# A change to a kernel

A Trainium2 kernel in Tile. Each change is traced through the code before it is run; then its result is given, and at the end why.

## The inputs

From the reference program:

~~~python
D_MODEL = 1024
BATCH = 1
SEQ = 2048
DEPTH = 2
N_MIXERS = 2
EPS = 1e-6
SSM_EXPAND = 2
SSM_D_INNER = SSM_EXPAND * D_MODEL
SSM_HEAD_DIM = 64
SSM_HEADS = SSM_D_INNER // SSM_HEAD_DIM
SSM_GROUPS = 8
SSM_HEADS_PER_GROUP = SSM_HEADS // SSM_GROUPS
SSM_STATE = 128
SSM_CONV = 4
SSM_CHUNK = 128
SSM_BC_DIM = SSM_GROUPS * SSM_STATE
SSM_CONV_DIM = SSM_D_INNER + 2 * SSM_BC_DIM
SSM_IN_DIM = SSM_D_INNER + SSM_CONV_DIM + SSM_HEADS
ATT_HEAD_DIM = 64
ATT_Q_HEADS = D_MODEL // ATT_HEAD_DIM
ATT_KV_HEADS = 4
ATT_GQA = ATT_Q_HEADS // ATT_KV_HEADS
ATT_WIDTH = ATT_Q_HEADS * ATT_HEAD_DIM
ATT_KV_WIDTH = ATT_KV_HEADS * ATT_HEAD_DIM
ATT_IN_DIM = 2 * ATT_WIDTH + 2 * ATT_KV_WIDTH
WINDOW = 128
ATT_BLOCK = 128
ROPE_THETA = 500000.0
ROPE_DIM = ATT_HEAD_DIM // 4
N_SSM_LAYERS = (DEPTH + 1) // 2
N_ATT_LAYERS = DEPTH // 2
kernel_name = "hybrid_ssd_swa_sink_trunk"
_drawn_inputs = setup_inputs
def setup_inputs(seed: int = 0) -> dict:
    key = jax.random.key(seed)
    ks = jax.random.split(key, 16)
    f32 = jnp.float32
    nS, nA = N_SSM_LAYERS, N_ATT_LAYERS
    x = jax.random.normal(ks[0], (BATCH, SEQ, D_MODEL), f32)
    positions = jnp.broadcast_to(jnp.arange(SEQ, dtype=jnp.int32), (BATCH, SEQ))
    pre_norm = 1.0 + 0.1 * jax.random.normal(ks[1], (DEPTH, D_MODEL), f32)
    post_norm = 1.0 + 0.1 * jax.random.normal(ks[2], (DEPTH, D_MODEL), f32)
    ssm_w_in = jax.random.normal(ks[3], (nS, D_MODEL, SSM_IN_DIM), f32) * D_MODEL ** -0.5
    ssm_conv_w = jax.random.normal(ks[4], (nS, SSM_CONV, SSM_CONV_DIM), f32) * SSM_CONV ** -0.5
    ssm_conv_b = 0.02 * jax.random.normal(ks[5], (nS, SSM_CONV_DIM), f32)
    dt0 = jnp.exp(jax.random.uniform(ks[6], (nS, SSM_HEADS), f32)
                  * (np.log(0.1) - np.log(0.001)) + np.log(0.001)).astype(f32)
    ssm_dt_bias = dt0 + jnp.log(-jnp.expm1(-dt0))
    ssm_a_log = jnp.log(jax.random.uniform(ks[7], (nS, SSM_HEADS), f32, 1.0, 16.0))
    ssm_d = 1.0 + 0.1 * jax.random.normal(ks[8], (nS, SSM_HEADS), f32)
    ssm_gate_norm = 1.0 + 0.1 * jax.random.normal(ks[9], (nS, SSM_D_INNER), f32)
    ssm_w_out = jax.random.normal(ks[10], (nS, SSM_D_INNER, D_MODEL), f32) * SSM_D_INNER ** -0.5
    att_w_in = jax.random.normal(ks[11], (nA, D_MODEL, ATT_IN_DIM), f32) * D_MODEL ** -0.5
    att_sinks = 0.5 * jax.random.normal(ks[12], (nA, ATT_Q_HEADS), f32)
    att_w_out = jax.random.normal(ks[13], (nA, ATT_WIDTH, D_MODEL), f32) * ATT_WIDTH ** -0.5
    return {"x": x, "positions": positions, "pre_norm": pre_norm, "post_norm": post_norm,
            "ssm_w_in": ssm_w_in, "ssm_conv_w": ssm_conv_w, "ssm_conv_b": ssm_conv_b,
            "ssm_dt_bias": ssm_dt_bias, "ssm_a_log": ssm_a_log, "ssm_d": ssm_d,
            "ssm_gate_norm": ssm_gate_norm, "ssm_w_out": ssm_w_out,
            "att_w_in": att_w_in, "att_sinks": att_sinks, "att_w_out": att_w_out}
def setup_inputs(seed=0):
    import zlib
    import numpy as np
    out = dict(_drawn_inputs(seed))
    spreads = {}
    factors = {'att_sinks': 8.0}
    for name, (base, spread) in spreads.items():
        noise = np.random.default_rng([zlib.crc32(name.encode()), seed]).standard_normal(out[name].shape)
        drawn = base * np.exp(spread * noise) if base else spread * noise
        out[name] = __import__('jax').numpy.asarray(drawn.astype(out[name].dtype))
    for name, factor in factors.items():
        out[name] = (out[name] * factor).astype(out[name].dtype)
    return out
~~~

## The kernel

This version passes the check below. Parts that the changes do not touch are left out, as marked.

~~~python
import math
from contextlib import ExitStack
import numpy as np
import concourse.bass as bass
import concourse.tile as tile
from concourse import mybir
from concourse._compat import with_exitstack
from concourse.masks import make_identity
F32 = mybir.dt.float32
F32R = mybir.dt.float32r
I32 = mybir.dt.int32
U32 = mybir.dt.uint32
AF = mybir.ActivationFunctionType
ALU = mybir.AluOpType
AX = mybir.AxisListType
PSUM = bass.MemoryType.PSUM
DRAM = bass.MemoryType.DRAM
P = 128
T = 2048
D = 1024
KD = D // P
DI = 2048
NG = 8
NH = 32
BLK = 512
EPS = 1e-6
XOFF = DI
BOFF = 2 * DI
COFF = 2 * DI + 1024
DTOFF = 2 * DI + 2048
QW = 1024
KVW = 256
AIN = 2560
def drain(g):
    for _ in g:
        pass
def interleave(main, cost, side, n_side):
    done, at = 0, 0.0
    for w in main:
        at += w
        want = min(n_side, int(at * n_side / cost))
        while done < want:
            next(side, None)
            done += 1
    drain(side)
class Trunk:
    def __init__(self, tc, io, out):
        self.tc = tc
        self.nc = tc.nc
        self.io = io
        self.out = out
    def consts(self, pool):
        nc = self.nc
        self.ident = pool.tile([P, P], F32, name="ident")
        make_identity(nc, self.ident)
        self.identr = pool.tile([P, P], F32R, name="identr")
        nc.vector.tensor_copy(self.identr, self.ident)
        self.ones = pool.tile([P, P], F32, name="ones")
        nc.gpsimd.memset(self.ones, 1.0)
        self.triu = pool.tile([P, P], F32, name="triu")
        nc.gpsimd.affine_select(self.triu, self.ones, pattern=[[1, P]], compare_op=ALU.is_ge,
                                fill=0.0, base=0, channel_multiplier=-1)
        self.mhalf = pool.tile([P, 1], F32, name="mhalf")
        nc.vector.memset(self.mhalf, -0.5)
    def rsqrt(self, out, ss, scale, eps, eng_scale=None):
        nc = self.nc
        nc.vector.tensor_scalar(out, ss, scale, eps, ALU.mult, ALU.add)
        nc.gpsimd.tensor_tensor(out, out, self.mhalf, ALU.pow)
    def mm3(self, ps, sh, sl, mh, ml, first, last):
        nc = self.nc
        nc.tensor.matmul(ps, sh, mh, start=first, stop=False)
        nc.tensor.matmul(ps, sh, ml, start=False, stop=False)
        nc.tensor.matmul(ps, sl, mh, start=False, stop=last)
    def prep(self, src, b, wn, hs, rss=None):
        nc = self.nc
        hi = self.big.tile([P, KD, BLK], F32R, tag="big", name="hi")
        lo = self.big.tile([P, KD, BLK], F32R, tag="big", name="lo")
        hs.append((hi, lo))
        n = BLK // P
        xts, rs = [], []
        def load(i):
            if i < n:
                xt = self.px.tile([P, D], F32, tag="px", name="xt")
                nc.sync.dma_start(xt, src[b * BLK + i * P:b * BLK + (i + 1) * P, :])
                xts.append(xt)
        def stats(i):
            if i >= n:
                return
            if rss is not None:
                rs.append(rss[:, 4 * b + i:4 * b + i + 1])
                return
            ss = self.sm.tile([P, 1], F32, tag="pss", name="ss", bufs=4)
            nc.scalar.activation(self.junk, xts[i], AF.Square, accum_out=ss)
            rs.append(self.sm.tile([P, 1], F32, tag="prs", name="rs", bufs=4))
            self.rsqrt(rs[i], ss, 1.0 / D, EPS)
        load(0)
        wn = wn() if callable(wn) else wn
        load(1)
        load(2)
        yield 0.0
        stats(0)
        for i in range(n):
            load(i + 3)
            stats(i + 1)
            xt = xts[i]
            nc.vector.scalar_tensor_tensor(xt, xt, rs[i], wn, ALU.mult, ALU.mult)
            for h in range(2):
                pool = self.pp if h else self.tp
                pt = pool.tile([P, 4, P], F32, tag="pj" if h else "tr", name="pt")
                for k in range(4):
                    nc.tensor.transpose(pt[:, k, :], xt[:, (4 * h + k) * P:(4 * h + k + 1) * P], self.ident)
                hv = hi[:, 4 * h:4 * h + 4, i * P:(i + 1) * P]
                lv = lo[:, 4 * h:4 * h + 4, i * P:(i + 1) * P]
                nc.scalar.activation(hv, pt, AF.Copy)
                nc.vector.tensor_tensor(lv, pt, hv.bitcast(F32), ALU.subtract)
            yield 0.0
    def split_w(self, src, cols):
        nc = self.nc
        kt = src.shape[0] // P
        raw = self.wp.tile([P, kt, cols], F32, tag="wr", name="wraw")
        nc.sync.dma_start(raw, src.rearrange("(k p) c -> p k c", p=P))
        hi = self.wp.tile([P, kt, cols], F32R, tag="wh", name="whi")
        nc.scalar.activation(hi, raw, AF.Copy)
        lo = self.wp.tile([P, kt, cols], F32R, tag="wl", name="wlo")
        nc.gpsimd.tensor_tensor(lo, raw, hi.bitcast(F32), ALU.subtract)
        return hi, lo
    def rope_tables(self, wp):
        nc = self.nc
        NT = T // P
        pi = wp.tile([NT, P], I32, name="posi")
        nc.sync.dma_start(pi, self.io["positions"][0].rearrange("(i p) -> i p", p=P))
        pf = wp.tile([NT, P], F32, name="posf")
        nc.vector.tensor_copy(pf, pi)
        pt = self.tp.tile([P, NT], F32, tag="tr", name="pt")
        nc.tensor.transpose(pt, pf, self.ident[0:NT, 0:NT])
        ang = wp.tile([P, NT, 8], F32, name="ang")
# ... lines 137 to 139 left out
        n = wp.tile([P, NT, 8], F32, name="rn")
# ... lines 141 to 143 left out
        nh = wp.tile([P, NT, 8], F32, name="rnh")
# ... lines 145 to 167 left out
    def out_load(self, ws, pool, tag, w_out, k0, nk, scale):
        nc = self.nc
        raws = []
        def load(j):
            if j < nk:
                raws.append(self.px.tile([P, D], F32, tag="px", name="oraw"))
                nc.sync.dma_start(raws[j], w_out[(k0 + j) * P:(k0 + j + 1) * P, :])
# ... lines 175 to 177 left out
        for j in range(nk):
            load(j + 2)
            if j % 4 == 0:
                hi = pool.tile([P, 4, D], F32R, tag=tag, name="oh")
                lo = pool.tile([P, 4, D], F32R, tag=tag, name="ol")
# ... lines 183 to 188 left out
    def out_piece(self, st, ws, src, i, k0, nk, kt, gated):
        nc = self.nc
        ts = slice(i * P, (i + 1) * P)
        yr = self.wp.tile([P, nk, P], F32, tag="wr", name="yr")
        nc.sync.dma_start(yr, src[k0 * P:(k0 + nk) * P, ts].rearrange("(k p) t -> p k t", p=P))
        yh = self.wp.tile([P, nk, P], F32R, tag="wh", name="yh")
        nc.scalar.activation(yh, yr, AF.Copy)
        yl = self.wp.tile([P, nk, P], F32R, tag="wl", name="yl")
        nc.gpsimd.tensor_tensor(yl, yr, yh.bitcast(F32), ALU.subtract)
        if gated:
            nc.scalar.activation(yr, yr, AF.Square, scale=0.5)
            red = self.sm.tile([P, P], F32, tag="red", name="red", bufs=3)
# ... lines 201 to 205 left out
        if k0 == 0:
            st["u"] = [self.pp.tile([P, 512], F32, tag="pj", name="u") for _ in range(2)]
# ... lines 208 to 215 left out
    def out_finish(self, st, i, xin, xout, pw, gated, rs=None):
        nc = self.nc
        ts = slice(i * P, (i + 1) * P)
        def small(name):
            return self.sm.tile([P, 1], F32, tag=name, name=name, bufs=2)
        xt = self.px.tile([P, D], F32, tag="px", name="xt")
        nc.sync.dma_start(xt, xin[ts, :])
        s2 = self.sm.tile([P, 2], F32, tag="s2", name="s2", bufs=2)
# ... lines 224 to 228 left out
        if gated:
            sy = self.tp.tile([P, 1], F32, tag="tr", name="sy")
# ... lines 231 to 239 left out
        v = self.px.tile([P, D], F32, tag="px", name="v")
# ... lines 241 to 249 left out
    def att(self, ctx, x1, oT, wn, rs1, hs0, wout, sts):
        nc, io = self.nc, self.io
        w_in = io["att_w_in"][0]
        KO, VO, GO = QW, QW + KVW, QW + 2 * KVW
        if True:
# ... lines 255 to 258 left out
            nsink = cp.tile([P, 16], F32, name="nsink")
            nc.sync.dma_start(nsink, io["att_sinks"][0].partition_broadcast(P))
            nc.vector.tensor_scalar(nsink, nsink, -1.0, None, ALU.mult)
            tril = cp.tile([P, P], F32, name="tril")
            nc.gpsimd.affine_select(tril, self.ones, pattern=[[-1, P]], compare_op=ALU.is_ge,
                                    fill=0.0, base=0, channel_multiplier=1)
            mprev = cp.tile([P, P], F32, name="mprev")
            nc.vector.tensor_tensor(mprev, self.ones, self.triu, ALU.subtract)
            tmask = tril.bitcast(U32).unsqueeze(1).to_broadcast([P, 2, P])
            ksave = [cp.tile([P, 2, P], F32R, name=f"ksave{n}") for n in range(4)]
            vsave = [cp.tile([P, 64], F32, name=f"vsave{n}") for n in range(4)]
            NS = 64
            S = [dict() for _ in range(NS)]
            gates = {}
            hss = {}
            def load_qkv(kv):
                ws = []
                for k in range(KD):
                    raw = wp.tile([P, 384], F32, tag="qr", name="qr", bufs=4)
# ... lines 278 to 281 left out
                    hi = wp.tile([P, 384], F32R, tag="qh", name="qh", bufs=10)
                    nc.scalar.activation(hi, raw, AF.Copy)
                    lo = wp.tile([P, 384], F32R, tag="ql", name="ql", bufs=10)
# ... lines 285 to 287 left out
            def gate_mm(kv, s, hs, wg):
                zz = ap.tile([P, 2, BLK], F32, tag="zz", name="zz")
                gates[kv, s] = zz
                hi, lo = hs[s]
                for c in range(2):
                    wh, wl = wg[c]
                    ps = self.pp.tile([P, BLK], F32, tag="pj", name="ps")
                    for k in range(KD):
                        self.mm3(ps, wh[:, k, :], wl[:, k, :], hi[:, k, :], lo[:, k, :], k == 0, k == KD - 1)
                        yield 0.65
                    nc.scalar.activation(zz[:, c, :], ps, AF.Tanh, scale=0.5)
                    nc.vector.scalar_tensor_tensor(zz[:, c, :], zz[:, c, :], 1.0, ps, ALU.add, ALU.mult)
            def proj(n, ws, hs):
# ... lines 301 to 303 left out
                ps = self.pp.tile([P, 6, 64], F32, tag="pj", name="ps")
# ... lines 305 to 310 left out
                qf = ap.tile([P, 5, 64], F32, tag="qf", name="qf")
                nc.scalar.activation(qf[:, :, 16:64], ps[:, 0:5, 16:64], AF.Copy)
                vt = vsave[kv] if (hf == 0 and i == 7) else ap.tile([P, 64], F32, tag="vt", name="vt", bufs=6)
                nc.vector.tensor_copy(vt, ps[:, 5, :])
                ti = 8 * hf + i
                m1 = ap.tile([P, 5, 16], F32, tag="m1", name="m1")
                m2 = ap.tile([P, 5, 16], F32, tag="m2", name="m2")
                def bc(t, a, b):
                    return t[:, ti, a:b].unsqueeze(1).to_broadcast([P, 5, b - a])
                nc.vector.tensor_tensor(m1, ps[:, 0:5, 0:16], bc(self.cs2, 0, 16), ALU.mult)
                nc.vector.tensor_tensor(m2[:, :, 0:8], ps[:, 0:5, 8:16], bc(self.sn2, 0, 8), ALU.mult)
                nc.vector.tensor_tensor(m2[:, :, 8:16], ps[:, 0:5, 0:8], bc(self.sn2, 8, 16), ALU.mult)
                nc.vector.tensor_tensor(qf[:, :, 0:16], m1, m2, ALU.add)
                qs = ap.tile([P, 4, 2, 64], F32R, tag="qs", name="qs")
                nc.scalar.activation(qs[:, :, 0, :], qf[:, 0:4, :], AF.Copy)
                nc.gpsimd.tensor_tensor(qs[:, :, 1, :], qf[:, 0:4, :], qs[:, :, 0, :].bitcast(F32), ALU.subtract)
                ks = ap.tile([P, 2, 2, 64], F32R, tag="ks", name="ks")
# ... lines 328 to 331 left out
            def stage_a(n):
                hf, kv, i = n // 32, n // 8 % 4, n % 8
                qs, ks = S[n]["qs"], S[n]["ks"]
                tq = self.tp.tile([P, 4, P], F32, tag="tr", name="tq")
                for r in range(4):
                    nc.tensor.transpose(tq[:, r, :].bitcast(F32R), qs[:, r].rearrange("p a b -> p (a b)"), self.identr)
                qT = ap.tile([P, 4, P], F32R, tag="qT", name="qT")
                nc.scalar.activation(qT, tq, AF.Copy)
                tk = self.pp.tile([P, 2, P], F32, tag="pj", name="tk")
                for v in range(2):
                    nc.tensor.transpose(tk[:, v, :].bitcast(F32R), ks[:, v].rearrange("p a b -> p (a b)"), self.identr)
                if i == 0:
                    kk = ap.tile([P, 2, 2 * P], F32R, tag="kk", name="kk", bufs=3)
# ... lines 345 to 349 left out
                if i < 7:
                    k2 = ap.tile([P, 2, 2 * P], F32R, tag="kk", name="kk", bufs=3)
# ... lines 352 to 356 left out
            def stage_b(n):
                hf, kv, i = n // 32, n // 8 % 4, n % 8
                first = hf == 0 and i == 0
                qT, kk = S[n]["qT"], S[n]["kk"]
                s = ap.tile([P, 4, P], F32, tag="s", name="s")
                a = P if first else 0
                if first:
                    nc.vector.memset(s, -1e30)
                for r2 in range(2):
                    sc = cpp.tile([P, 2, 2 * P], F32, tag="sc", name="sc", bufs=2)
                    for e in range(2):
                        for v in range(2):
                            nc.tensor.matmul(sc[:, e, a:], qT[:, 2 * r2 + e, :], kk[:, v, a:],
                                             start=v == 0, stop=v == 1)
                    sv = s[:, 2 * r2:2 * r2 + 2, :]
                    if not first:
                        nc.scalar.activation(sv, sc[:, :, 0:P], AF.Copy)
                    nc.vector.copy_predicated(sv, tmask, sc[:, :, P:2 * P])
                mx = ap.tile([P, 4], F32, tag="mx", name="mx")
                nc.vector.reduce_max(mx, s, axis=AX.X)
                nm = ap.tile([P, 4], F32, tag="nm", name="nm")
                ns = nsink[:, 4 * kv:4 * kv + 4]
                nc.vector.scalar_tensor_tensor(nm, mx, -0.125, ns, ALU.mult, ALU.min)
                es = ap.tile([P, 4], F32, tag="es", name="es")
                nc.vector.tensor_tensor(es, nm, ns, ALU.subtract)
                nc.scalar.activation(es, es, AF.Exp)
                ds = ap.tile([P, 4], F32, tag="ds", name="ds")
# ... lines 384 to 390 left out
            def stage_c(n):
                hf, kv, i = n // 32, n // 8 % 4, n % 8
                p = S[n]["p"]
                tt = self.tp.tile([P, 4, P], F32, tag="tr", name="tt")
                for r in range(4):
                    nc.tensor.transpose(tt[:, r, :], p[:, r, :], self.ident)
                pc = ap.tile([P, 4, P], F32, tag="pc", name="pc")
                nc.vector.tensor_tensor(pc, tt, self.triu.unsqueeze(1).to_broadcast([P, 4, P]), ALU.mult)
                pp = None
                if not (hf == 0 and i == 0):
                    pp = ap.tile([P, 4, P], F32, tag="pp", name="pp")
                    nc.vector.tensor_tensor(pp, tt, mprev.unsqueeze(1).to_broadcast([P, 4, P]), ALU.mult)
                S[n].update(pc=pc, pp=pp)
            def stage_d(n):
                hf, kv, i = n // 32, n // 8 % 4, n % 8
                pc, pp, vt = S[n]["pc"], S[n]["pp"], S[n]["vt"]
                ot = cpp.tile([P, 2, P], F32, tag="o", name="ot")
                vp = None
                if pp is not None:
                    vp = S[n - 1]["vt"] if i else vsave[kv]
                pv = pc.rearrange("p (a e) i -> p e a i", e=2)
                for e in range(2):
                    nc.tensor.matmul(ot[64 * e:64 * e + 64], vt, pv[:, e], start=True, stop=pp is None)
                if pp is not None:
                    pv = pp.rearrange("p (a e) i -> p e a i", e=2)
                    for e in range(2):
                        nc.tensor.matmul(ot[64 * e:64 * e + 64], vp, pv[:, e], start=False, stop=True)
                if i % 2 == 0:
                    og = ap.tile([P, 2, 2 * P], F32, tag="og", name="og")
                    S[n]["og"] = og
                else:
                    og = S[n - 1]["og"]
                zz = gates[kv, i // 4]
                nc.vector.tensor_tensor(og[:, :, (i % 2) * P:(i % 2) * P + P], ot,
                                        zz[:, :, (i % 4) * P:(i % 4) * P + P], ALU.mult)
                if i % 2 == 1:
                    t0 = (8 * hf + i - 1) * P
                    nc.sync.dma_start(
                        oT[256 * kv:256 * kv + 256, t0:t0 + 2 * P].rearrange("(a p) t -> p a t", p=P), og)
            def lagged(f, n):
                if 0 <= n < NS:
                    f(n)
            gate = iter(())
            head = iter(())
            hs = hs0
            for n in range(NS + 3):
                pr = iter(())
                if n < NS:
                    hf, kv, i = n // 32, n // 8 % 4, n % 8
                    if n == 28:
                        hs2 = []
                        pre = self.prep(x1, 2, wn, hs2, rs1)
                        next(pre)
                    if 28 <= n < 32:
                        next(pre)
                    if n == 32:
                        drain(pre)
                        hs = hs2
                    if n % 32 == 0:
                        pre = self.prep(x1, 2 * hf + 1, wn, hs, rs1)
                        next(pre)
                    if i == 0:
                        wg = [self.split_w(w_in[:, GO + 256 * kv + P * c:GO + 256 * kv + P * c + P], P)
                              for c in range(2)]
                        ws = load_qkv(kv)
                    if i % 4 == 0:
                        drain(gate)
                        gate = gate_mm(kv, i // 4, hs, wg)
                        if n % 32 == 0:
                            drain(gate)
                    if n % 32 < 4:
                        next(pre)
                    pr = proj(n, ws, hs)
                if n == NS - 4:
                    drain(self.out_load(wout, self.big, "big", io["att_w_out"][0], 0, 4, lambda k: 0.5))
                if n == NS:
                    drain(self.out_load(wout, self.big, "big", io["att_w_out"][0], 4, 4, lambda k: 0.5))
                    def heads():
                        for j in range(2):
                            yield from self.out_piece(sts[j], wout, oT, j, 0, 4, KD, False)
                    head = heads()
                def part(last=False):
                    next(pr, None)
                    next(gate, None)
                    next(head, None)
                    if n % 4 != 3:
                        next(gate, None) if not last else None
                    if last:
                        drain(pr)
                part()
                lagged(stage_c, n - 3)
# ... lines 482 to 487 left out
                if n % 4 == 2:
                    drain(gate)
            drain(head)
    def ssm_consts(self, pool):
        nc, io = self.nc, self.io
        def bcast(ap, n, name):
            t = pool.tile([P, n], F32, name=name)
            nc.sync.dma_start(t, ap.partition_broadcast(P))
            return t
        self.abc = bcast(io["ssm_a_log"][0], NH, "abc")
        nc.scalar.activation(self.abc, self.abc, AF.Exp)
        nc.vector.tensor_scalar(self.abc, self.abc, -1.0, None, ALU.mult)
        self.dtb = bcast(io["ssm_dt_bias"][0], NH, "dtb")
        d = bcast(io["ssm_d"][0], NH, "dall")
        self.dch = pool.tile([P, NH // 2], F32, name="dch")
        d2 = d.rearrange("p (t two) -> p t two", two=2)
        nc.vector.tensor_copy(self.dch[0:64], d2[0:64, :, 0])
        nc.vector.tensor_copy(self.dch[64:P], d2[64:P, :, 1])
        self.cw = pool.tile([P, 4, 32], F32, name="cw")
        self.cb = pool.tile([P, 32], F32, name="cb")
        rows = self.px.tile([P, 8, P], F32, tag="px", name="rows")
        rw, rb, rg = rows[:, 0, :], rows[0:32, 1, :], rows[0:16, 2, :]
        nc.sync.dma_start(rw, io["ssm_conv_w"][0].rearrange("k (t p) -> (k t) p", p=P))
        nc.sync.dma_start(rb, io["ssm_conv_b"][0].rearrange("(t p) -> t p", p=P))
        pt = self.tp.tile([P, P], F32, tag="tr", name="pt")
        nc.tensor.transpose(pt, rw, self.ident)
        nc.vector.tensor_scalar(self.cw.rearrange("p k t -> p (k t)"), pt, 0.5, None, ALU.mult)
        pt = self.tp.tile([P, 32], F32, tag="tr", name="pt")
        nc.tensor.transpose(pt, rb, self.ident[0:32, 0:32])
        nc.vector.tensor_scalar(self.cb, pt, 0.5, None, ALU.mult)
        nc.sync.dma_start(rg, io["ssm_gate_norm"][0].rearrange("(t p) -> t p", p=P))
        pt = self.tp.tile([P, 16], F32, tag="tr", name="pt")
        nc.tensor.transpose(pt, rg, self.ident[0:16, 0:16])
        nc.vector.tensor_scalar(self.gn, pt, 0.5, None, ALU.mult)
        self.halo = pool.tile([P, 32, 3], F32, name="halo")
        self.hsave = [pool.tile([P, 256], F32, name=f"hsave{g}") for g in range(NG)]
    def dt_proj(self, pool, hs, tabs, atd):
        nc, io = self.nc, self.io
        raw = self.wp.tile([P, KD, NH], F32, tag="wr", name="dtraw")
        nc.sync.dma_start(raw, io["ssm_w_in"][0][:, DTOFF:DTOFF + NH].rearrange("(k p) c -> p k c", p=P))
        ws = self.wp.tile([P, KD, 2, NH], F32R, tag="wh", name="dtw")
        nc.scalar.activation(ws[:, :, 0, :], raw, AF.Copy)
        nc.gpsimd.tensor_tensor(ws[:, :, 1, :], raw, ws[:, :, 0, :].bitcast(F32), ALU.subtract)
        tps = self.tp.tile([P, 8, 2, NH], F32, tag="tr", name="tps")
        for s in range(2):
            ps = self.pp.tile([2 * NH, BLK], F32, tag="pj", name="ps")
            for k in range(KD):
                for m, h in enumerate(hs[s]):
                    nc.tensor.matmul(ps, ws[:, k, :, :].rearrange("p a h -> p (a h)"), h[:, k, :],
                                     start=k == 0 and m == 0, stop=k == KD - 1 and m == 1)
            cm = self.px.tile([P, D], F32, tag="px", name="cm")[0:2 * NH, 0:BLK]
            nc.vector.tensor_copy(cm, ps)
            for c in range(4):
                nc.tensor.transpose(tps[:, 4 * s + c, :, :].rearrange("p a h -> p (a h)"),
                                    cm[:, c * P:(c + 1) * P], self.ident[0:2 * NH, 0:2 * NH])
        tmp = self.px.tile([P, 4, 256], F32, tag="px", name="tmp")
        v = tmp[:, 0, :].rearrange("p (c h) -> p c h", h=NH)
# ... lines 545 to 551 left out
        nc.vector.tensor_scalar(s, u, 2.0, None, ALU.add)
        yield
        nc.vector.reciprocal(s, s)
        yield
        nc.vector.tensor_tensor(s, s, u, ALU.mult)
        q = tmp[:, 3, :]
# ... lines 558 to 561 left out
        for c in cs[1:]:
            yield
            nc.vector.scalar_tensor_tensor(r, r, c, q, ALU.add, ALU.mult)
        nc.vector.scalar_tensor_tensor(r, r, 2.0, s, ALU.add, ALU.mult)
        yield "tables"
        dt = pool.tile([P, 8, NH], F32, tag="dt", name="dt", bufs=1)
        dtf = dt.rearrange("p c h -> p (c h)")
# ... lines 569 to 571 left out
        acp = self.pp.tile([P, 256], F32, tag="pj", name="acp")
        nc.tensor.matmul(acp, self.triu, vf, start=True, stop=True)
        acs = pool.tile([P, 8, NH], F32, tag="acs", name="acs", bufs=1)
        acsf = acs.rearrange("p c h -> p (c h)")
        nc.vector.tensor_copy(acsf, acp)
        tot = self.pp.tile([P, 256], F32, tag="pj", name="tot")
        nc.tensor.matmul(tot, self.ones, vf, start=True, stop=True)
        cd = pool.tile([P, 8, NH], F32, tag="cd", name="cd", bufs=1)
        nc.scalar.activation(cd.rearrange("p c h -> p (c h)"), tot, AF.Exp)
        w2 = pool.tile([P, 8, NH], F32, tag="w2", name="w2", bufs=1)
# ... lines 582 to 586 left out
        a4 = self.px.tile([P, 4, 64], F32, tag="px", name="a4")
        nc.vector.tensor_copy(a4, acs.rearrange("p c (g r) -> p r (c g)", r=4))
        tps = self.pp.tile([64, 4, P], F32, tag="pj", name="tps")
        for r in range(4):
            nc.tensor.transpose(tps[:, r, :], a4[:, r, :], self.ident)
        at = self.px.tile([P, D], F32, tag="px", name="at")[0:64, 0:512]
        nc.vector.tensor_copy(at, tps.rearrange("p r l -> p (r l)"))
        nc.sync.dma_start(atd, at)
        tabs.update(dt=dt, acs=acs, cd=cd, w2=w2, atd=atd)
    def ssm_proj(self, ap, hs, hf, g, res, preps, dtg, tail, start):
        nc = self.nc
        w_in = self.io["ssm_w_in"][0]
        plan = {"B": (BOFF + g * P, 16 + g), "C": (COFF + g * P, 24 + g),
                "x0": (XOFF + 2 * g * P, 2 * g), "x1": (XOFF + (2 * g + 1) * P, 2 * g + 1),
                "z0": (2 * g * P, None), "z1": ((2 * g + 1) * P, None)}
        order = [(n, s) for n in plan for s in range(2)]
        if preps:
            yield from preps[0]
            order[0:4] = [("B", 0), ("C", 0), ("B", 1), ("C", 1)]
        if tail:
            order[8:12] = [("z0", 0), ("z1", 0), ("z0", 1), ("z1", 1)]
        ws = {}
        dt_done = False
        for at, (name, s) in enumerate(order):
            if preps and 0 < at < 2:
                for _ in range(2):
                    yield next(preps[1])
            if preps and at == 2:
                yield from preps[1]
            col, ct = plan[name]
            if s == 0:
                ws[name] = self.split_w(w_in[:, col:col + P], P)
            wh, wl = ws[name]
            if at == 0 and preps:
                next(preps[1])
            hi, lo = hs[s]
            ps = self.pp.tile([P, BLK], F32, tag="pj", name="ps")
            for k in range(KD):
                self.mm3(ps, wh[:, k, :], wl[:, k, :], hi[:, k, :], lo[:, k, :], k == 0, k == KD - 1)
                if k % 2 == 1:
                    yield 1.3
                    if tail and at > 9:
                        next(tail, None)
                    if dtg and at > 4 and not dt_done:
                        dt_done = next(dtg, None) == "tables"
            if start and at == 0:
                start()
            if ct is None:
                zz = ap.tile([P, BLK], F32, tag=name, name="zz", bufs=3)
                nc.scalar.activation(zz, ps, AF.Tanh, scale=0.5)
                nc.vector.scalar_tensor_tensor(zz, zz, 1.0, ps, ALU.add, ALU.mult)
                res[name, s] = zz
                continue
            raw = ap.tile([P, 3 + BLK], F32, tag="raw", name="raw", bufs=2)
            if hf == 0 and s == 0:
                nc.vector.memset(raw[:, 0:3], 0.0)
            else:
                nc.vector.tensor_copy(raw[:, 0:3], self.halo[:, ct, :])
            nc.scalar.activation(raw[:, 3:3 + BLK], ps, AF.Copy)
            if not (hf == 1 and s == 1):
                nc.vector.tensor_copy(self.halo[:, ct, :], raw[:, BLK:BLK + 3])
            acc = ap.tile([P, BLK], F32, tag="cacc", name="acc", bufs=2)
            nc.scalar.activation(acc, ps, AF.Identity, bias=self.cb[:, ct:ct + 1],
                                 scale=self.cw[:, 3, ct:ct + 1])
            for j in range(3):
                nc.vector.scalar_tensor_tensor(acc, raw[:, j:j + BLK], self.cw[:, j, ct:ct + 1],
                                               acc, ALU.mult, ALU.add)
            sx = ap.tile([P, BLK], F32, tag=name, name="sx", bufs=4 if name in ("B", "C") else 3)
# ... lines 655 to 657 left out
    def ssm_scan(self, sp, yp, tabs, hf, g, res, yT):
        nc = self.nc
        dt, acs, cd, w2, atd = (tabs[k] for k in ("dt", "acs", "cd", "w2", "atd"))
        hprev = self.hsave[g] if hf else None
        ysb = None
        abs_ = []
        def load(c):
            ab = sp.tile([P, 4, P], F32, tag="ab", name="ab")
            j = c * 8 + g
            nc.sync.dma_start(ab.rearrange("p r l -> p (r l)"), atd[j].partition_broadcast(P))
            abs_.append(ab)
        def stage1(c):
            ab = abs_[c]
# ... lines 671 to 673 left out
            pt = (yp.tile([P, 4, P], F32, tag="y", name="pt", bufs=2) if c % 2
                  else self.tp.tile([P, 4, P], F32, tag="tr", name="pt"))
            nc.tensor.transpose(pt[:, 0, :], x0[:, sl], self.ident)
            nc.tensor.transpose(pt[:, 1, :], x1[:, sl], self.ident)
            nc.tensor.transpose(pt[:, 2, :], Bt[:, sl], self.ident)
            nc.tensor.matmul(pt[:, 3, :], Bt[:, sl], Ct[:, sl], start=True, stop=True)
            xv = pt[:, 0:2, :].rearrange("p a (h d) -> p (a h) d", d=64)
            xd = sp.tile([P, 4, 64], F32, tag="xd", name="xd")
            hb = dt[:, c, 4 * g:4 * g + 4].unsqueeze(2).to_broadcast([P, 4, 64])
            nc.vector.tensor_tensor(xd, xv, hb, ALU.mult)
            xw = sp.tile([P, 4, 64], F32, tag="xw", name="xw", bufs=1)
# ... lines 685 to 687 left out
            xh = sp.tile([P, 256], F32R, tag="xh", name="xh")
            nc.scalar.activation(xh, xf, AF.Copy)
            xl = sp.tile([P, 256], F32R, tag="xl", name="xl")
            nc.gpsimd.tensor_tensor(xl, xf, xh.bitcast(F32), ALU.subtract)
            bh = sp.tile([P, P], F32R, tag="bh", name="bh")
            nc.scalar.activation(bh, pt[:, 2, :], AF.Copy)
            bl = sp.tile([P, P], F32R, tag="bl", name="bl")
            nc.vector.tensor_tensor(bl, pt[:, 2, :], bh.bitcast(F32), ALU.subtract)
            cbm = sp.tile([P, P], F32, tag="cbm", name="cbm")
            nc.vector.tensor_tensor(cbm, pt[:, 3, :], self.triu, ALU.mult)
            dec = sp.tile([P, 4, P], F32, tag="dec", name="dec")
            for r in range(4):
                nc.scalar.activation(dec[:, r, :], ab[:, r, :], AF.Relu, scale=-1.0,
                                     bias=acs[:, c, 4 * g + r:4 * g + r + 1])
            ce = None
            if not (hf == 0 and c == 0):
                ce = ab
                nc.scalar.activation(ce, ab, AF.Exp)
                nc.gpsimd.tensor_tensor(ce, ce, Ct[:, sl].unsqueeze(1).to_broadcast([P, 4, P]), ALU.mult)
            nc.scalar.activation(dec, dec, AF.Exp, scale=-1.0)
            nc.vector.tensor_tensor(dec, dec, cbm.unsqueeze(1).to_broadcast([P, 4, P]), ALU.mult)
            return xd, (bh, bl, xh, xl), dec, ce
        def stage2(c, st, hprev, ysb):
            s, o = divmod(c, 4)
            sl = slice(o * P, (o + 1) * P)
            xd, bx, dec, ce = st
            sps = yp.tile([P, 256], F32, tag="st", name="sps")
            self.mm3(sps, *bx, True, True)
            hn = self.hsave[g] if (hf == 0 and c == 7) else sp.tile([P, 256], F32, tag="hst", name="hn")
            if hprev is None:
                nc.vector.tensor_copy(hn, sps)
            elif not (hf == 1 and c == 7):
                hb = cd[:, c, 4 * g:4 * g + 4].unsqueeze(2).to_broadcast([P, 4, 64])
                hd = sp.tile([P, 4, 64], F32, tag="hd", name="hd", bufs=1)
                nc.gpsimd.tensor_tensor(hd, hprev.rearrange("p (h d) -> p h d", d=64), hb, ALU.mult)
                nc.vector.tensor_tensor(hn, hd.rearrange("p h d -> p (h d)"), sps, ALU.add)
            yt = yp.tile([P, 2, P], F32, tag="y", name="yt", bufs=2)
            for pr in range(2):
                for e in range(2):
                    r = 2 * pr + e
                    nc.tensor.matmul(yt[64 * e:64 * e + 64, pr, :], xd[:, r, :], dec[:, r, :],
                                     start=True, stop=ce is None)
                if ce is not None:
                    for e in range(2):
                        r = 2 * pr + e
                        nc.tensor.matmul(yt[64 * e:64 * e + 64, pr, :], hprev[:, 64 * r:64 * r + 64], ce[:, r, :],
                                         start=False, stop=True)
            for pr in range(2):
# ... lines 736 to 739 left out
                nc.gpsimd.tensor_tensor(yv, yv, res[f"z{pr}", s][:, sl], ALU.mult)
            return hn
        load(0)
        load(1)
        st = stage1(0)
        yield
        for c in range(8):
            s, o = divmod(c, 4)
            if o % 2 == 0:
                ysb = sp.tile([P, 2, 2 * P], F32, tag="ysb", name="ysb")
            nxt = stage1(c + 1) if c < 7 else None
            yield
            hprev = stage2(c, st, hprev, ysb)
            if c < 6:
                load(c + 2)
            st = nxt
            if o % 2 == 1:
                t0 = (8 * hf + c - 1) * P
                nc.sync.dma_start(
                    yT[2 * g * P:(2 * g + 2) * P, t0:t0 + 2 * P].rearrange("(a p) t -> p a t", p=P), ysb)
            yield
    def pool(self, ctx, name, bufs=1, **kw):
        return ctx.enter_context(self.tc.tile_pool(name=name, bufs=bufs, reuse_waits="tile", **kw))
    def bcast(self, pool, ap, **kw):
        t = pool.tile([P, D], F32, name="bc", **kw)
        self.nc.sync.dma_start(t, ap.partition_broadcast(P))
        return t
    def run(self, ctx):
        tc, nc, io = self.tc, self.nc, self.io
        dp = ctx.enter_context(tc.tile_pool(name="scratch", bufs=1, space=DRAM))
        yT = dp.tile([DI, T], F32, name="yT")
        x1 = dp.tile([T, D], F32, name="x1")
        atds = [dp.tile([64, 512], F32, name=f"atd{hf}") for hf in range(2)]
        oT = dp.tile([D, T], F32, name="oT")
        x = io["x"][0]
        cp = self.pool(ctx, "consts")
        self.big = self.pool(ctx, "big", 4)
        self.px = self.pool(ctx, "px", 5)
        self.wp = self.pool(ctx, "wp", 2)
        self.sm = self.pool(ctx, "sm", 2)
        self.pp = self.pool(ctx, "pp", 4, space=PSUM)
        self.tp = self.pool(ctx, "tp", 1, space=PSUM)
        self.consts(cp)
        self.junk = cp.tile([P, D], mybir.dt.bfloat16, name="junk")
        self.gn = cp.tile([P, 16], F32, name="gn")
        self.cs2 = cp.tile([P, T // P, 16], F32, name="cs2")
        self.sn2 = cp.tile([P, T // P, 16], F32, name="sn2")
        with ExitStack() as actx:
            ac = self.pool(actx, "a_c")
            ap = self.pool(actx, "a_a", 2)
            sp = self.pool(actx, "a_s", 2)
            yp = self.pool(actx, "a_p", 1, space=PSUM)
            side = iter(())
            def wn():
                return self.bcast(cp, io["pre_norm"][0], tag="wn")
            w_out = io["ssm_w_out"][0]
            sts = [dict() for _ in range(T // P)]
            ws, hnext = [], []
            pieces = [self.out_piece(sts[i], ws, yT, i, 0, 8, 16, True) for i in range(2)]
            def scale(k):
                return self.gn[:, k:k + 1]
            load = self.out_load(ws, self.big, "big", w_out, 0, 8, scale)
            def first(scan):
                next(load)
                next(pieces[0])
                yield
                for _ in range(4):
                    next(scan)
                    yield
                    next(load)
                    yield
                for _ in range(3):
                    next(scan)
                    yield
            for hf in range(2):
                tabs = {}
                hs, hnext = hnext, []
                for g in range(NG):
                    res = {}
                    preps, dtg, tail = None, None, None
                    if g == 0:
                        preps = [self.prep(x, s, wn, hs) if hf == 0 and s == 0 else iter(()) if s == 0
                                 else self.prep(x, 2 * hf + s, wn, hs) for s in range(2)]
                        dtg = self.dt_proj(ac, hs, tabs, atds[hf])
                    if hf == 0 and g == 0:
                        drain(preps[0])
                    start = (lambda: self.ssm_consts(ac)) if hf == 0 and g == 0 else None
                    scan = self.ssm_scan(sp, yp, tabs, hf, g, res, yT)
                    if g == NG - 1:
                        tail = self.prep(x, 2, wn, hnext) if hf == 0 else first(scan)
                    cost = 56 if g == 0 else 52 if hf and g == NG - 1 else 58
                    interleave(self.ssm_proj(ap, hs, hf, g, res, preps, dtg, tail, start), cost, side, 17)
                    if dtg:
                        drain(dtg)
                    if tail:
                        drain(tail)
                    side = scan
            tails = [self.out_piece(sts[i], ws, yT, i, 8, 8, 16, True) for i in range(2)]
            def head():
                next(pieces[1])
                for w in pieces[0]:
                    next(load, None)
                    yield w
                next(tails[0])
                yield from pieces[1]
            interleave(head(), 15, side, 10)
        wn = self.bcast(cp, io["pre_norm"][1], tag="wn")
        rs1 = cp.tile([P, T // P], F32, name="rs1")
        hs = []
        with ExitStack() as bctx:
            bp = self.pool(bctx, "b_w", 4)
            bc = self.pool(bctx, "b_c")
            load = self.out_load(ws, bp, "bw", w_out, 8, 8, scale)
            drain(load)
            pw = self.bcast(bc, io["post_norm"][0])
            for i in range(T // P):
                if i > 1:
                    drain(self.out_piece(sts[i], ws, yT, i, 0, 8, 16, True))
                tail = tails[i] if i < 2 else self.out_piece(sts[i], ws, yT, i, 8, 8, 16, True)
                if i == T // P - 1:
                    interleave(tail, 10, self.prep(x1, 0, wn, hs, rs1), 5)
                else:
                    drain(tail)
                self.out_finish(sts[i], i, x, x1, pw, True, rs1[:, i:i + 1])
                if i == 2:
                    self.rope_tables(bc)
        ws, sts = [], [dict() for _ in range(T // P)]
        with ExitStack() as cctx:
            self.att(cctx, x1, oT, wn, rs1, hs, ws, sts)
        with ExitStack() as dctx:
            dc = self.pool(dctx, "d_c")
            pw = self.bcast(dc, io["post_norm"][1])
            for i in range(T // P):
                for k0 in (0, 4):
                    if i < 2 and k0 == 0:
                        continue
                    drain(self.out_piece(sts[i], ws, oT, i, k0, 4, KD, False))
                self.out_finish(sts[i], i, x1, self.out, pw, False)
def trunk(tc, io, out):
    t = Trunk(tc, io, out)
    with ExitStack() as ctx:
        t.run(ctx)
_INS = ["x", "positions", "pre_norm", "post_norm", "ssm_w_in", "ssm_conv_w", "ssm_conv_b", "ssm_dt_bias",
        "ssm_a_log", "ssm_d", "ssm_gate_norm", "ssm_w_out", "att_w_in", "att_sinks", "att_w_out"]
def kernel(**inputs):
    import concourse.bacc as bacc
    from concourse.bass_utils import run_bass_kernel_spmd
    nc = bacc.Bacc("TRN2", target_bir_lowering=False, num_devices=1)
    arrays, io = {}, {}
    for name in _INS:
        a = np.ascontiguousarray(inputs[name])
        arrays[f"in_{name}"] = a
        io[name] = nc.dram_tensor(f"in_{name}", a.shape, mybir.dt.from_np(a.dtype), kind="ExternalInput").ap()
    out = nc.dram_tensor("out_x", (1, T, D), F32, kind="ExternalOutput").ap()
    with tile.TileContext(nc) as tc:
        trunk(tc, io, out[0])
    r = run_bass_kernel_spmd(nc, [arrays], core_ids=[0])
    return r.results[0]["out_x"]
~~~

## The check

Each version is built for the chip and then run in the instruction-level simulator with its race detector on. The run must end, and the outputs must be finite and agree with the reference within bounds. A version can fail by a data race, a semaphore race, a deadlock, NaN or inf, wrong values, a read of memory that it has not written, or a refusal by the build. The simulator fills memory that was never written with NaN and refuses most reads of bytes that still belong to an earlier tile. Tile gives a tile its slot at its first write; tiles of one tag take their slots in the order in which the code first writes them, while other ready work may be reordered; a deadlock over slots is found when the kernel is built.

## Change 1, to the kernel above

~~~diff
--- before.py
+++ after.py
@@ -505,20 +505,17 @@
         nc.vector.tensor_copy(self.dch[64:P], d2[64:P, :, 1])
         self.cw = pool.tile([P, 4, 32], F32, name="cw")
         self.cb = pool.tile([P, 32], F32, name="cb")
-        rows = self.px.tile([P, 8, P], F32, tag="px", name="rows")
-        rw, rb, rg = rows[:, 0, :], rows[0:32, 1, :], rows[0:16, 2, :]
-        nc.sync.dma_start(rw, io["ssm_conv_w"][0].rearrange("k (t p) -> (k t) p", p=P))
-        nc.sync.dma_start(rb, io["ssm_conv_b"][0].rearrange("(t p) -> t p", p=P))
+        rows = pool.tile([P, 2, P], F32, name="rows")
+        nc.sync.dma_start(rows[:, 0, :], io["ssm_conv_w"][0].rearrange("k (t p) -> (k t) p", p=P))
+        nc.sync.dma_start(rows[0:32, 1, :], io["ssm_conv_b"][0].rearrange("(t p) -> t p", p=P))
+        nc.sync.dma_start(rows[32:48, 1, :], io["ssm_gate_norm"][0].rearrange("(t p) -> t p", p=P))
         pt = self.tp.tile([P, P], F32, tag="tr", name="pt")
-        nc.tensor.transpose(pt, rw, self.ident)
+        nc.tensor.transpose(pt, rows[:, 0, :], self.ident)
         nc.vector.tensor_scalar(self.cw.rearrange("p k t -> p (k t)"), pt, 0.5, None, ALU.mult)
-        pt = self.tp.tile([P, 32], F32, tag="tr", name="pt")
-        nc.tensor.transpose(pt, rb, self.ident[0:32, 0:32])
-        nc.vector.tensor_scalar(self.cb, pt, 0.5, None, ALU.mult)
-        nc.sync.dma_start(rg, io["ssm_gate_norm"][0].rearrange("(t p) -> t p", p=P))
-        pt = self.tp.tile([P, 16], F32, tag="tr", name="pt")
-        nc.tensor.transpose(pt, rg, self.ident[0:16, 0:16])
-        nc.vector.tensor_scalar(self.gn, pt, 0.5, None, ALU.mult)
+        pt = self.tp.tile([P, 48], F32, tag="tr", name="pt")
+        nc.tensor.transpose(pt, rows[0:48, 1, :], self.ident[0:48, 0:48])
+        nc.vector.tensor_scalar(self.cb, pt[:, 0:32], 0.5, None, ALU.mult)
+        nc.vector.tensor_scalar(self.gn, pt[:, 32:48], 0.5, None, ALU.mult)
         self.halo = pool.tile([P, 32, 3], F32, name="halo")
         self.hsave = [pool.tile([P, 256], F32, name=f"hsave{g}") for g in range(NG)]
     def dt_proj(self, pool, hs, tabs, atd):
@@ -600,12 +597,35 @@
                 "x0": (XOFF + 2 * g * P, 2 * g), "x1": (XOFF + (2 * g + 1) * P, 2 * g + 1),
                 "z0": (2 * g * P, None), "z1": ((2 * g + 1) * P, None)}
         order = [(n, s) for n in plan for s in range(2)]
+        ws, pss = {}, {}
+        def weights(name):
+            col = plan[name][0]
+            ws[name] = self.split_w(w_in[:, col:col + P], P)
+        def products(name, s, t0=0, t1=BLK):
+            if name not in ws:
+                weights(name)
+            wh, wl = ws[name]
+            hi, lo = hs[s]
+            if (name, s) not in pss:
+                pss[name, s] = self.pp.tile([P, BLK], F32, tag="pj", name="ps")
+            for k in range(KD):
+                self.mm3(pss[name, s][:, t0:t1], wh[:, k, :], wl[:, k, :], hi[:, k, t0:t1], lo[:, k, t0:t1],
+                         k == 0, k == KD - 1)
+                if k % 2 == 1:
+                    yield 1.3
+        if start:
+            next(preps[0])
+            weights("B")
+            next(preps[0])
+            yield from products("B", 0, 0, BLK // 2)
+            next(preps[0])
+            weights("C")
+            yield from products("C", 0, 0, BLK // 2)
         if preps:
             yield from preps[0]
             order[0:4] = [("B", 0), ("C", 0), ("B", 1), ("C", 1)]
         if tail:
             order[8:12] = [("z0", 0), ("z1", 0), ("z0", 1), ("z1", 1)]
-        ws = {}
         dt_done = False
         for at, (name, s) in enumerate(order):
             if preps and 0 < at < 2:
@@ -613,22 +633,18 @@
                     yield next(preps[1])
             if preps and at == 2:
                 yield from preps[1]
-            col, ct = plan[name]
-            if s == 0:
-                ws[name] = self.split_w(w_in[:, col:col + P], P)
-            wh, wl = ws[name]
+            ct = plan[name][1]
             if at == 0 and preps:
+                if not start:
+                    weights(name)
                 next(preps[1])
-            hi, lo = hs[s]
-            ps = self.pp.tile([P, BLK], F32, tag="pj", name="ps")
-            for k in range(KD):
-                self.mm3(ps, wh[:, k, :], wl[:, k, :], hi[:, k, :], lo[:, k, :], k == 0, k == KD - 1)
-                if k % 2 == 1:
-                    yield 1.3
-                    if tail and at > 9:
-                        next(tail, None)
-                    if dtg and at > 4 and not dt_done:
-                        dt_done = next(dtg, None) == "tables"
+            for w in products(name, s, BLK // 2 if start and at < 2 else 0):
+                yield w
+                if tail and at > 9:
+                    next(tail, None)
+                if dtg and at > 4 and not dt_done:
+                    dt_done = next(dtg, None) == "tables"
+            ps = pss[name, s]
             if start and at == 0:
                 start()
             if ct is None:
@@ -790,8 +806,11 @@
             sp = self.pool(actx, "a_s", 2)
             yp = self.pool(actx, "a_p", 1, space=PSUM)
             side = iter(())
+            wns = []
             def wn():
-                return self.bcast(cp, io["pre_norm"][0], tag="wn")
+                if not wns:
+                    wns.append(self.bcast(cp, io["pre_norm"][0], tag="wn"))
+                return wns[0]
             w_out = io["ssm_w_out"][0]
             sts = [dict() for _ in range(T // P)]
             ws, hnext = [], []
@@ -821,8 +840,6 @@
                         preps = [self.prep(x, s, wn, hs) if hf == 0 and s == 0 else iter(()) if s == 0
                                  else self.prep(x, 2 * hf + s, wn, hs) for s in range(2)]
                         dtg = self.dt_proj(ac, hs, tabs, atds[hf])
-                    if hf == 0 and g == 0:
-                        drain(preps[0])
                     start = (lambda: self.ssm_consts(ac)) if hf == 0 and g == 0 else None
                     scan = self.ssm_scan(sp, yp, tabs, hf, g, res, yT)
                     if g == NG - 1:
~~~

### Trace

1. The hunks, in order.
- Hunk 1 (`ssm_consts`): `rows` leaves `self.px` (tag "px", [P, 8, P]) for the `a_c` pool as [P, 2, P]. The gate norm DMA goes to `rows[32:48, 1, :]`. One 48-row transpose into `pt` [P, 48] (tag "tr") replaces two, and `cb` and `gn` read columns 0:32 and 32:48 of it.
- Hunk 2 (`ssm_proj`, head): `weights` and `products` are added, with dicts `ws` and `pss`. When `start` is set, `preps[0]` is stepped three times with half-block products of B and C between the steps. Tags: "wr", "wh", "wl", "pj".
- Hunk 3 (`ssm_proj`, loop): `products` replaces the inline loop. With `start` and `at < 2` it begins at column 256.
- Hunk 4 (`run`): `wn()` caches one tile.
- Hunk 5 (`run`): `drain(preps[0])` before group 0 of half 0 is removed.

2. Hunk 1. DMA targets are rows 0:32 and 32:48 of plane 1, so partitions 0:48 of `rows[0:48, 1, :]` are all written before the transpose. The stationary input is [48, 128], the identity is `self.ident[0:48, 0:48]`, and the output is [128, 48] fp32, 192 bytes per partition in one bank. `gn` is allocated in `run` from `cp`; `cb` from `a_c`. Column 32+t of `pt` is gate row t, as `gn` needs. Plane 1 rows 48:128 are unwritten, but nothing reads them. `rows[:, 0, :]` is 4 × 32 = 128 rows, all written. Growth is 1024 bytes per partition; the pool total cannot be formed because lines are left out. VectorE reads of a PSUM slice at column 32 (byte 128) are element-aligned. This hunk closes.

3. Hunk 4. `wn()` formerly made a new "wn" tile per prep in `cp`, which has bufs=1; now the first tile serves every prep of half 0, the tail prep and half 1. Its contents are always `io["pre_norm"][0]`. The later `wn = self.bcast(cp, io["pre_norm"][1], tag="wn")` reuses the slot; it is written after all those readers in code order, and Tile orders the reuse through the release. No prep of layer 0 runs after it. Closed.

4. Hunk 2, accumulation. Does the second half's `start` spoil the first half? `ps` is [P, 512] fp32, 2048 bytes, exactly one bank. The first half writes columns 0:256 with `start` at k = 0 and finishes at k = 7. Later, columns 256:512 open with `start` again in the same bank. The Trainium skill's PSUM page states that `first_mm` clears the written bits of the whole bank over the quadrants, not the data. Columns 0:256 already hold their finished sum and receive no further matmul, so they survive. C has its own bank, so the groups of B and C do not meet.

5. Hunk 2, slots of "pj" (4). In code order: `pt` of block 0, B's `ps`, `pt` of block 1, C's `ps`, then `pt` of blocks 2 and 3. B and C hold two slots until their evacuation in the loop, which follows `yield from preps[0]`. The other two serve the transposes, whose readers (the ACT copy and the VectorE subtraction) depend on nothing in B or C but, for block 1, B's first products, which need no later "pj" slot. Even under strict rotation, block 2's `pt` takes block 0's slot, and block 3's `pt` would wait on B. B's second half needs block 3, so strict rotation would be a cycle; a free-pool choice gives block 1's slot instead. The allocation is from a free pool, so the question is answered by block 1's slot being free.

6. Weight slots: "wr", "wh" and "wl" have two each. B and C fill them. At `order` entries 0 to 3 only B and C are used, and `weights(name)` runs only if `name not in ws`; x0 then takes B's slots after ("B", 1) has been issued. For half 1, `weights("B")` runs at `at == 0`, and C's split happens inside `products`. `ws` and `pss` are local to one `ssm_proj` call, so groups do not mix. Closed.

7. Hunk 2, operand order: which columns of `hi` exist when the first products run? `prep` has these yields. The first comes after `load(0)`, `wn()`, `load(1)`, `load(2)`; no `hi` column is written there. After that comes one yield per loop trip i, and trip i writes `hi[:, 4 * h:4 * h + 4, i * P:(i + 1) * P]` and the same of `lo`, 128 columns.
- First `next(preps[0])`: runs to the yield after the loads. `hs.append((hi, lo))` has run, so `hs[0]` exists. Columns written: none.
- `weights("B")`: the B split.
- Second `next(preps[0])`: `stats(0)`, then trip i = 0. Columns written: 0:128.
- `yield from products("B", 0, 0, BLK // 2)`: t0 = 0, t1 = 256. At k = 0 `mm3` takes `hi[:, 0, 0:256]` and `lo[:, 0, 0:256]`.
Columns 128:256 have no writer yet.

8. Can anything else step `preps[0]` in between? `interleave` steps `side`, which is `iter(())` in group 0 of half 0. `dtg` and `tail` are not touched in `products`. The old `drain(preps[0])` before the loop, which had made all four blocks complete, is gone by hunk 5. The third `next(preps[0])`, which runs trip i = 1 and writes 128:256, comes after the B products in the code. Tile tracks it as a write after a read, so it waits for the B matmuls; it cannot move ahead of them.

9. What do those bytes hold? `hi` and `lo` are the first two tiles of `self.big` (4 slots, tag "big"), [P, 8, 512], and no earlier tile has used these slots. Trip 0 touches each k plane only at 0:128. So the moving operand at 128:256 of every k plane is never-written SBUF, which the simulator fills with NaN. The very first matmul of B reads it.

10. Does a later step overwrite the result? The loop calls `products("B", 0, 256)` for at = 0, which covers columns 256:512 only. Columns 128:256 of B's `ps` keep what came from the unwritten operand. They would then flow through `raw`, `acc` and `sx` to the scan. For C the same call is after trip 1, so 0:256 is written there and that half is sound. Group B alone is hit.

11. Remaining places. Second halves: `yield from preps[0]` finishes trips 2 and 3 before the loop, so 256:512 is written in both `hi` and `lo`. `next(preps[1])` at `at == 0` appends `hs[1]` before ("B", 1) needs it, and `yield from preps[1]` at `at == 2` completes its four trips. `start()` still runs after the at = 0 products and before `self.cb` and `self.cw` are read. These are in order.

12. Weighing. The single fault is certain on every schedule: B's first half-block reads columns 128:256 of `hi` and `lo` one prep trip before they are written. It is met at the first real matmul of the kernel. Its cause is a read of never-written memory; NaN in later values would be the consequence of that same read and comes second. The forecast is a failure on an unwritten read, with NaN as the nearest other way it could be reported.

Verdict before the run: it reads memory that it has not written, or goes out of bounds (chance of passing: 3 in 100).

### Result

The version read memory that it had not written, or went out of bounds.

~~~text
RuntimeError: Attempt to read data for sbuf tensor hi_112 (id: 15) accessed memory that's partially uninitialized
~~~

## Trying a fix

Steps 7 and 9 found this: `hi_112` is the `hi` of block 0's `prep`, partially uninitialized because B's first matmul reads columns 0:256 after trip 0 has written only 0:128. Trip 1 has to come before `products("B", 0, 0, BLK // 2)`.

~~~diff
--- before.py
+++ after.py
@@ -618,6 +618,6 @@
             weights("B")
             next(preps[0])
+            next(preps[0])
             yield from products("B", 0, 0, BLK // 2)
-            next(preps[0])
             weights("C")
             yield from products("C", 0, 0, BLK // 2)
~~~

Three steps of `preps[0]` now write columns 0:256 of `hi` and `lo` before B reads them. The "pj" order becomes two transposes, B, C, two transposes, so four slots suffice even in rotation. C's `ps` stays open across two steps of `preps[1]`, but two slots are free. The 1024 bytes of `rows` and the second `start` in one bank are the remaining risks, and both look small. Chance of passing: 88 in 100.

The patched version passed the check.

The pass confirms that B's first half may be read once trip 1 has run, so the patch cures the fault; no chip ran it. It gives up B's products between trips 0 and 1. Starting B's later call at column 128, with a first call of 0:128, would also mend it. "two slots are free" undercounts: B's `ps` is evacuated at `at == 0`, so only C's is held, leaving three. No run tested a hunk alone.

## Why change 1 failed

One trip fills 128 columns, by the code, and an unwritten read by a product's matmul is refused, by the check; a product may therefore cover only the columns of finished trips. Before the change, `drain(preps[0])` finished all four trips first.

A chip would be harmed, as the code settles: the matmuls would use leftover bytes, and B's later call covers only 256:512. Not run.

The trace in hindsight. Step 7 decided it, counting 128 columns written against 256 read; steps 8 and 9 excluded another writer.

Step 1, "between the steps": only B's products lie between the three steps; C's follow the third, ahead of `yield from preps[0]`.

Step 6, "`weights(name)` runs only if `name not in ws`": at entry 0 the call under `if not start` makes no such test. Neither slip touches the finding.

Step 5's strict rotation was a supposition. The patched version's pass shows that its own "pj" order builds, with the two halves of each `ps` sharing one bank as step 4 argued; of the failing order only its having built is known.

Step 10's path through `sx` rests partly on left-out lines.

To carry over. When a drained producer generator is replaced by single steps interleaved with its consumer, count the yields that write nothing, such as one after the loads, and compare the columns written so far with the columns each product reads.
